# A change to a kernel

A Trainium2 kernel in Tile. Each change is traced through the code before it is run; then its result is given, and at the end why.

## The inputs

From the reference program:

~~~python
D_MODEL = 1024
BATCH = 1
SEQ = 1024
DEPTH = 1
DEC_BATCH = 8
DEC_SEQ = 8
PAST_LEN = 4096
PAGE_SIZE = 128
HEAD_DIM = 64
ATTN_W = D_MODEL // 2
CONV_W = D_MODEL // 4
POOL_W = D_MODEL - ATTN_W - CONV_W
MIX_W = ATTN_W + CONV_W + POOL_W
N_Q_HEADS = ATTN_W // HEAD_DIM
N_KV_HEADS = 2
Q_PER_KV = N_Q_HEADS // N_KV_HEADS
KV_W = N_KV_HEADS * HEAD_DIM
N_BRANCH = 3
CONV_HEADS = CONV_W // HEAD_DIM
CONV_K = 3
CONV_BUF = CONV_K - 1
POOL_WINDOWS = (2, 4, 8, 16)
POOL_GROUPS = len(POOL_WINDOWS)
POOL_GW = POOL_W // POOL_GROUPS
POOL_BUF = max(POOL_WINDOWS) - 1
CMP_BLOCK = 32
CMP_STRIDE = 16
SLC_BLOCK = 64
N_SLC = 16
WINDOW = 512
SLC_QBLOCK = 64
WIN_QBLOCK = 128
FFN_HIDDEN = -(-(8 * D_MODEL) // (3 * 256)) * 256
IN_WIDTHS = (ATTN_W,) + (KV_W,) * 6 + (N_Q_HEADS * N_BRANCH,) + (CONV_W,) * 3 + (POOL_W,)
IN_W = sum(IN_WIDTHS)
IN_SPLITS = tuple(np.cumsum(IN_WIDTHS)[:-1].tolist())
EPS = 1e-6
NEG = -1e30
FORCE = 1e4
ATTN_SCALE = HEAD_DIM ** -0.5
~~~

The reference program's inputs, by name, type and shape:

~~~text
x_prompt: float32 [1, 1024, 1024]
x_sample: float32 [8, 8, 1024]
cache_nsa_kv: float32 [1, 320, 128, 4, 2, 64]
state_win_kv: float32 [1, 8, 512, 2, 2, 64]
state_conv: float32 [1, 8, 2, 256]
state_pool: float32 [1, 8, 15, 256]
page_table: int32 [8, 32]
c_prompt: float32 [1, 1024]
c_sample: float32 [8, 1024]
norm_mix: float32 [1, 1024]
norm_ffn: float32 [1, 1024]
w_ada: float32 [1, 1024, 6144]
b_ada: float32 [1, 6144]
w_in: float32 [1, 1024, 2328]
w_out: float32 [1, 1024, 1024]
q_norm: float32 [1, 64]
k_norm: float32 [1, 3, 64]
cmp_pe: float32 [1, 2, 32, 64]
cmp_w1: float32 [1, 2, 2048, 64]
cmp_w2: float32 [1, 2, 64, 64]
conv_w: float32 [1, 3, 256]
conv_bias: float32 [1, 256]
pool_w: float32 [1, 4, 64, 64]
pool_scale: float32 [1, 256]
w_up: float32 [1, 1024, 5632]
w_down: float32 [1, 2816, 1024]
~~~

## The kernel

This version passes the check below. Parts that the changes do not touch are left out, as marked.

~~~python
from contextlib import ExitStack
import concourse.bass as bass
import concourse.tile as tile
from concourse import mybir
from concourse._compat import with_exitstack
F32 = mybir.dt.float32
F32R = mybir.dt.float32r
BF16 = mybir.dt.bfloat16
I32 = mybir.dt.int32
AF = mybir.ActivationFunctionType
OP = mybir.AluOpType
AX = mybir.AxisListType
PSUM = bass.MemoryType.PSUM
DRAM = bass.MemoryType.DRAM
P = 128
D = 1024
KT = D // P
SEQ = 1024
# ... lines 19 to 21 left out
T = SEQ + NS
CHUNKS = [(0, 384), (384, 384), (768, 320)]
HALF = 272
QUARTERS = [(HALF * c, HALF) for c in range(4)]
PRODUCTS = (4, 5, 2, 1, 3, 7, 6)
DOWN = ((1, 2), (3, 4), (5, 6), (7, 8), (0, 9), (10,))
RAW = (0, 10)
DOWN_PRODUCTS = (2, 1, 6, 7, 4, 5, 3)
STORED = {1: 0, 2: 1, 3: 2, 5: 3, 6: 4, 7: 5, 4: 6}
HID = 2816
NH = HID // P
AHEAD_W = 3
PAGES = 32
NPOOL = 320
NCMP = 255
NEG = -1e30
FORCE = 1e4
MARGIN = 1.2
AHEAD = 2000
EARLY = 3
PACE = 0.5
# ... lines 43 to 48 stand in the diff
    "yT": (P, KT, T),
    "kcvcT": (P, 2, T),
    "kskwT": (P, 2, T),
    "vtok": (9, P, 256),
    "winKV": (NB, P, 4, 256),
    "convP": (P, 2, 2),
    "convS": (P, 2, NB, 2),
    "poolP": (P, 2, 15),
    "poolS": (P, 2, NB, 15),
}
class Kernel:
    def __init__(self, ctx, tc, ins, outs):
        self.ctx, self.tc, self.nc, self.i, self.o = ctx, tc, tc.nc, ins, outs
        self.ps_ctx = None
        self.t = {"pe": 0.0, "act": 0.0, "dve": 0.0, "pool": 0.0, "dma": 0.0}
        self.table = None
        self.tasks = []
    def use(self, eng, cost, ready=0.0, table=None):
        if table is not None and table != self.table:
# ... lines 68 to 71 left out
    def spawn(self, prio, gen):
        self.tasks.append([prio if callable(prio) else lambda: prio, 0.0, gen])
    def run(self, *tasks):
        for prio, gen in tasks:
            self.spawn(prio, gen)
# ... lines 77 to 86 left out
    def hold(self, test):
        n = 0
        while not test():
            n += 1
            assert n < 100000
            yield self.t["pe"] + 0.25
# ... lines 93 to 143 left out
    def split(self, hi, lo, src, n, ready=0.0, eng="dve"):
        self.last_hi = self.nc.scalar.activation(hi, src, AF.Copy)
        r = self.use("act", 0.09 + n * 0.00084, ready)
        return self.combine(lo, src, hi.bitcast(F32), OP.subtract, n, r, eng)
# ... lines 148 to 156 left out
    def pool(self, name, side="right", **kw):
        return self.tc.tile_pool(name=name, bufs=1, side=side, reuse_waits="tile", **kw)
    def constants(self):
        nc, i = self.nc, self.i
        c = self.ctx.enter_context(self.pool("const", "left"))
        self.c = c
        self.dram = self.ctx.enter_context(self.tc.tile_pool(name="dram", bufs=1, space=DRAM))
# ... lines 164 to 167 left out
        self.pt = c.tile([1, NB * PAGES], I32, name="pt")
# ... lines 169 to 201 left out
    def pool_counts(self):
        nc, c = self.nc, self.c
        with self.pool("ctmp") as tp:
            pc = tp.tile([P, 16], F32, name="pc")
            nc.gpsimd.iota(pc, pattern=[[1, 16]], base=1, channel_multiplier=0, allow_small_or_imprecise_dtypes=True)
            pm = tp.tile([P, 2, 16], F32, name="pm")
# ... lines 208 to 210 left out
            nc.vector.reciprocal(self.pcnt, pm)
    def masks(self, c):
        nc = self.nc
        with self.pool("ctmp") as tp:
            z = tp.tile([P, P], F32, name="z")
            nc.gpsimd.memset(z, 0.0)
            def mask(out, n, pattern, base, cm, op):
                m = tp.tile([P, P], F32, name="m", bufs=3)
                nc.gpsimd.affine_select(out=m[:, :n], in_=z[:, :n], compare_op=op, fill=NEG, base=base,
                                        pattern=pattern, channel_multiplier=cm)
                nc.vector.tensor_copy(out, m[:, :n])
            self.m_slc = c.tile([P, SEQ], BF16, name="m_slc")
            nc.gpsimd.memset(self.m_slc, 0.0)
            mask(self.m_slc[:, SEQ - P:], P, [[-1, P]], 0, 1, OP.is_ge)
            self.m_edge = c.tile([P, 5 * P], BF16, name="m_edge")
            nc.gpsimd.memset(self.m_edge, 0.0)
            mask(self.m_edge[:, :P], P, [[1, P]], 0, -1, OP.is_gt)
            nc.vector.tensor_copy(self.m_edge[:, 4 * P:], self.m_slc[:, SEQ - P:])
            self.m_cmp = c.tile([P, 63], BF16, name="m_cmp")
            nc.gpsimd.memset(self.m_cmp, 0.0)
            mask(self.m_cmp[:, 55:], 8, [[-16, 8]], -15, 1, OP.is_ge)
            self.rowok = c.tile([P, 1], F32, name="rowok")
# ... lines 233 to 265 stand in the diff
        w = tp.tile([P, 8], F32, name="w")
        nc.gpsimd.iota(w, pattern=[[1, 8]], base=0, channel_multiplier=0, allow_small_or_imprecise_dtypes=True)
        self.m_win = c.tile([P, 512], BF16, name="m_win")
# ... lines 269 to 275 stand in the diff
        nc.vector.tensor_scalar(self.sel.rearrange("a p r -> a (p r)"), si.rearrange("a p b g t -> a (p b g t)"),
                                0.0, None, op0=OP.is_equal)
        hi = tp.tile([P, 8], F32, name="hi")
        for b2 in range(2):
            nc.gpsimd.iota(hi[64 * b2:64 * b2 + 64], pattern=[[-8, 8]], base=0, channel_multiplier=1,
                           allow_small_or_imprecise_dtypes=True)
        hg = tp.tile([P, 8], F32, name="hg")
        nc.vector.tensor_scalar(hg, hi, 0.0, None, op0=OP.is_ge)
        self.hind = c.tile([P, 8], F32, name="hind")
        nc.vector.scalar_tensor_tensor(self.hind, hi, 7.0, hg, op0=OP.is_le, op1=OP.mult)
    def square_sum(self, pool, ss, x, k, n, ready, width=384, eng="dve"):
        nc = self.nc
        sq = ss if k == 0 else pool.tile([P, width], F32, name="n_t", bufs=3)
        nc.scalar.activation(sq[:, :n], x, AF.Square)
        r = self.use("act", 0.09 + n * 0.00084, ready, table="silu")
        if k:
            r = self.combine(ss[:, :n], ss[:, :n], sq[:, :n], OP.add, n, r, eng)
        return r + 0.1
    def ordered(self, eng, f):
        with self.tc.issue_after(self.order[eng].ins) if eng in self.order else ExitStack():
            self.order[eng] = f()
        return self.order[eng]
    def front(self, h, np_, ap, tp):
# ... lines 299 to 303 left out
        X = lambda dst, src: self.ordered("sp", lambda: nc.sync.dma_start(dst, src))
        w = [tp.tile([P, KT, 280], F32R, name="wt_" + z) for z in ("hi", "lo")]
# ... lines 306 to 309 left out
        x = [tp.tile([P, KT, 384], F32, name="x0"),
# ... lines 311 to 315 left out
        work = lambda: np_.tile([P, 384], F32, name="n_t", bufs=2)
        size = [384, 384, SEQ - CHUNKS[2][0]]
# ... lines 318 to 347 left out
        def square(c, k):
            n = CHUNKS[c][1]
            t = ss if k == 0 else work()[:, :n]
# ... lines 351 to 353 left out
        def hi(c, k):
            A(h[c][0][:, k, :size[c]], x[c][:, k, :size[c]], AF.Copy)
        def lo(c, k):
# ... lines 357 to 360 left out
        def sums(c):
# ... lines 362 to 365 left out
            V("reciprocal", rt[c], rt[c])
# ... lines 367 to 403 left out
        for k in range(KT):
            square(0, k)
            hi(0, k)
            lo(0, k)
# ... lines 408 to 431 left out
        run(hi, 1, range(4))
        run(lo, 1, range(4))
        out(0, t0)
        run(hi, 1, range(4, 8))
        run(lo, 1, range(4, 8))
# ... lines 437 to 455 left out
        run(hi, 2, range(8))
        run(lo, 2, range(8))
# ... lines 458 to 464 left out
        v = x[2][:, :, SEQ - CHUNKS[2][0]:]
# ... lines 466 to 490 left out
        part = work()[:, 0:280]
        A(part, m[:, 0:280], AF.Copy)
        m = self.bank()
        M(m[:, 0:280], self.mean_d, part, True, True)
# ... lines 495 to 540 left out
    def gather(self, dst, name, b, p0, n, share=0):
        nc = self.nc
        E = mybir.EngineType
        for eng, et, a, m in ((nc.sync, E.SP, 0, n - share), (nc.gpsimd, E.Pool, n - share, share)):
            if m:
                _, regs = nc.values_load_multi_w_load_instructions(
                    self.pt[0:1, b * PAGES + p0 + a:b * PAGES + p0 + a + m], engines=[et], min_val=0,
                    max_val=NPOOL - 1, skip_runtime_bounds_check_because="page tables hold page numbers of the pool")
# ... lines 549 to 556 left out
    def compress(self, pool, batches, ahead):
        nc = self.nc
        last = batches[-1] * 4 + 3 + ahead
        yield from self.hold(lambda: self.tok_last)
        if not self.compressing:
            self.compressing = True
            yield from self.hold(lambda: self.w_load)
            yield from self.compress_setup(pool)
        for b in batches:
            yield from self.hold(lambda: self.post_free)
# ... lines 567 to 588 left out
            self.spawn(0, self.compress_post(pool, b, vt, pre, r))
# ... lines 590 to 605 left out
    def compress_prompt(self, pool):
        nc = self.nc
        yield from self.hold(lambda: self.cmp_done == EARLY)
        raw = self.stream_tile()
        dst = raw.rearrange("p n (v k g c) -> p v g n k c", v=2, k=KT, g=2)
        src = self.kcv[:, :, 0:SEQ].rearrange("p v (n c k q) -> p v q n k c", n=8, c=8, k=KT)
# ... lines 612 to 617 left out
        yield from self.hold(lambda: self.post_free)
# ... lines 619 to 627 left out
        self.spawn(0, self.compress_post(pool, None, vt, pre, r, 64))
    def compress_post(self, pool, b, vt, pre, r, w=256):
# ... lines 630 to 674 left out
        nc.vector.reciprocal(sq, sq)
# ... lines 676 to 682 left out
    def weights(self, pool, srcs, bufs=2, raw_bufs=2, lo_eng="dve"):
        nc = self.nc
        st = {"l": 0, "s": 0, "g": 0, "raw": {}, "hl": {}}
        def load():
            i = st["l"]
            if i < len(srcs):
                if i == 0:
                    st["hi"] = pool.tile([P, D], F32R, name="w_hi", bufs=bufs)
# ... lines 691 to 696 left out
        def split():
            i = st["s"]
            if i < len(srcs):
# ... lines 700 to 702 left out
                hi = st["hi"] if i == 0 else pool.tile([P, D], F32R, name="w_hi", bufs=bufs)
                lo = pool.tile([P, D], F32R, name="w_lo", bufs=bufs)
                r = self.split(hi, lo, t, D, at, lo_eng)
                v = lambda a: a.rearrange("p (k m) -> p k m", m=P)
                st["hl"][i] = (v(hi), v(lo), r)
# ... lines 708 to 721 left out
    def head_norm(self, pool, out, acc, n, gain, tag="b", done=None):
        nc = self.nc
        with self.tc.high_priority(offset=AHEAD):
# ... lines 725 to 728 left out
        with self.tc.high_priority(offset=AHEAD):
# ... lines 730 to 733 left out
            nc.vector.reciprocal(sq[:, :n], sq[:, :n])
# ... lines 735 to 739 left out
    def conv_steps(self, pool, j):
        nc = self.nc
        u = pool.tile([P, 2 + SEQ], F32, name="u")
# ... lines 743 to 753 left out
        def ch_(ch, acc):
            c0, n = CHUNKS[ch]
            np_ = min(n, SEQ - c0)
# ... lines 757 to 767 left out
            if ch == 2:
                nc.gpsimd.dma_start(self.o["convP"][:, j], u[:, SEQ:SEQ + 2])
# ... lines 770 to 776 left out
    def pooling_steps(self, pool, j):
# ... lines 778 to 783 left out
        L = 15 + SEQ
# ... lines 785 to 789 left out
        def step(ch, acc):
            c0, n = CHUNKS[ch]
            np_ = min(n, SEQ - c0)
# ... lines 793 to 796 left out
            if ch == 2:
                self.spawn(0, finish(r))
        def finish(r):
            nc.gpsimd.dma_start(self.o["poolP"][:, j], e[:, SEQ:SEQ + 15])
# ... lines 801 to 825 left out
            for c0, n in CHUNKS:
                m = self.bank()
                np_ = min(n, SEQ - c0)
# ... lines 829 to 831 left out
                y = pool.tile([P, 384], F32, name="py")
# ... lines 833 to 837 left out
    def input_projection(self, h):
        nc = self.nc
        zp_ = self.pool("zout", "left")
# ... lines 841 to 845 left out
        norm_, ada_, tok_ = self.pool("norm"), self.pool("ada"), self.pool("tok", "left")
# ... lines 847 to 853 left out
        zq_ = self.pool("zq", "left")
# ... lines 855 to 857 left out
        self.ada2 = self.pool("ada2", "left")
        self.ada_pool = self.ada2.__enter__()
        with self.pool("z", "left") as z:
            load, split, get = self.weights(z, [self.i["win"][ORDER.index(n)] for n in order], raw_bufs=2, bufs=2)
            def tiles(names, step):
                for nm in names:
                    w = get()
                    load()
                    for ch, (c0, n) in enumerate(CHUNKS):
                        yield max(w[2], max(self.h_at[ch]))
                        if nm in PINNED:
                            heads = self.heads
                            acc = self.project(w, h, ch, n, None, range(KT // 2))
                            yield from self.hold(lambda: self.heads > heads)
# ... lines 872 to 881 left out
            def qk(nm, ch, acc, c0, n):
# ... lines 883 to 888 left out
                self.spawn(0, self.head_norm(hn, out, acc, n, gain, done=done))
# ... lines 890 to 903 left out
            self.spawn(0.6, self.up_weights_ahead())
            self.spawn(0.5, self.late_ada())
# ... lines 906 to 908 left out
            self.spawn(lambda: 0.9 if self.octets <= PACE * (self.z_steps - z0) else 1.5, self.compress_more())
# ... lines 910 to 915 left out
            with self.pool("pooling") as pl:
                self.pooled = 0
                for j, names in ((0, ["ks"]), (1, ["kw"])):
# ... lines 919 to 921 left out
                    yield from self.hold(lambda: self.pooled > j)
            yield from self.hold(lambda: self.formed == AHEAD_W)
            yield from tiles(["q0", "q1", "q2", "q3"], qk)
            yield from self.hold(lambda: self.prompt_at and self.heads == 18 and 5 in self.ada_at)
            hn_.__exit__(None, None, None)
        self.ada2.__exit__(None, None, None)
    def up_weights_ahead(self):
# ... lines 929 to 932 left out
        slot = 0
        for j in range(AHEAD_W):
            yield from self.hold(lambda: self.z_steps >= UNIT_STEPS[j])
# ... lines 936 to 995 left out
                        nc.vector.tensor_tensor(mod[:, h, j, x], v[:, :, 0:9],
                                                bada[:, h, j, x][:, :, None].to_broadcast([P, 2, 9]), op=OP.add)
                self.give(tag, self.use("dve", 0.8, self.t["pe"]))
            if r == 4:
                nc.vector.scalar_tensor_tensor(self.s2, self.mod[:, 4], 1.0,
                                               self.norm2[:, :, None].to_broadcast([P, KT, 9]), op0=OP.add, op1=OP.mult)
            self.ada_at[r] = self.ada_at[r + 1] = self.use("dve", 0.3, self.t["pe"]) + 0.2
    def key_stacks(self):
        nc = self.nc
        for j in range(2):
            kh, kl = self.K[j]
            for a, n, src in ((64, SEQ, self.ksw[:, j, 0:SEQ]), (0, 64, self.kcp)):
                self.stacks_at = self.split(kh[:, a:a + n], kl[:, a:a + n], src, n, eng="pool" if j else "dve")
                yield max(self.t["dve"], self.t["act"]) - 1.0
    def prompt_attention(self, pool):
        units = [(j, half, br) for j in range(8) for half in range(2) for br in ("slc", "win")]
        self.acc = None
        yield self.stacks_at
        for u, (j, half, br) in enumerate(units):
# ... lines 1015 to 1021 stand in the diff
        self.qs = [pool.tile([P, 4, P], F32R, name=x, bufs=2) for x in ("qh", "ql")]
        self.split(*self.qs, self.q[:, :, j * P:(j + 1) * P], 512)
    def scores(self, pool, u, j, half, br):
        nc, qs = self.nc, self.qs
        nc_ = 8 * j + 7
        ns = (j + 1) * P
        w0 = max(0, j - 4) * P
        nw = ns - w0
        zc = self.m_cmp[:, 56 - 8 * j:56 - 8 * j + nc_]
        if br == "slc":
            kj, off = 0, (0 if j < 7 else 64)
            seg = [(1, 64 - off, ns)] + ([(0, 0, nc_)] if j < 7 else [])
            lo, hi, mask, m0 = off, 64 + ns, self.m_slc, SEQ - ns - 64
        else:
            kj, off = 1, 64 + w0
            seg = [(2, 0, nw)] + ([(0, nw, nc_)] if j == 7 else [])
            lo, hi = 64 + w0, 64 + ns
            mask, m0 = (self.m_edge, -64 - w0) if j >= 4 else (self.m_slc, SEQ - ns - 64)
        cut = [lo, hi] if hi - lo <= 512 else [lo, lo + (hi - lo + 127) // 128 * 64, hi]
        banks = []
        for a, b in zip(cut, cut[1:]):
            ka = max(a, 64)
            parts = [(0, ka - off, ka - a, b - ka, mask[:, m0 + ka:m0 + b])]
            if a == 0:
                parts.append((1, 0, 0, nc_, zc))
            banks.append(([(a, 0, b - a)], parts))
        if br == "win" and j == 7:
# ... lines 1049 to 1055 stand in the diff
            r = 2 * half + hl
            st = pool.tile([P, 2, 2, 4], F32, name="st", bufs=6)
            t = [0.0, 0.0]
            for x, (pieces, parts) in enumerate(banks):
                S = []
                for g in range(2):
                    S.append((yield from self.bank_of("S")))
                def score(g, a, p0, n, z):
                    s = slice(64 * g, 64 * g + 64)
                    return self.mm(S[g][:, p0:p0 + n], qs[z == 2][s, r], K[z == 1][s, a:a + n], z == 0, z == 2)
                self.together([lambda v=(g, *piece, z): score(*v) for piece in pieces for z in range(3) for g in (1, 0)])
                for g in range(2):
                    t[g] = self.t["pe"] + 0.1
                    for (y, col, p0, n, mk) in parts:
                        z = x if y == 0 else 0
                        self.last_evac = nc.vector.tensor_tensor_reduce(out=Pt[:, 2 * g + hl, col:col + n], in0=S[g][:, p0:p0 + n], in1=mk,
                                                       scale=-1.0, scalar=3e38, op0=OP.add, op1=OP.min,
                                                       accum_out=st[:, g, y, z:z + 1])
                        t[g] = self.use("dve", 0.07 + n * 0.00105, t[g])
                    self.give("S", t[g])
# ... lines 1076 to 1078 left out
            for y, (b, col, n) in enumerate(seg):
                sy = st[:, :, y]
                for g in range(2):
                    Ps = Pt[:, 2 * g + hl, col:col + n]
                    nc.scalar.activation(Ps, Ps, AF.Exp, scale=-1.0, bias=sy[:, g, 0:1], accum_out=sy[:, g, 1:2])
                    ta = self.use("act", 0.14 + n * 0.00042, t[g] + 0.1, table="exp")
                nc.vector.reciprocal(sy[:, :, 2:3], sy[:, :, 1:2])
# ... lines 1086 to 1090 left out
                for g in range(2):
                    Ps = Pt[:, 2 * g + hl, col:col + n]
# ... lines 1093 to 1098 left out
        self.spawn(0, self.values(pool, u, j, half, br, Pt, seg, ready + 1.2))
    def values(self, pool, u, j, half, br, Pt, seg, ready):
        nc = self.nc
        w0 = max(0, j - 4)
        tiles = []
# ... lines 1104 to 1112 left out
        yield from self.hold(lambda: self.v_done == u)
        if br == "slc":
# ... lines 1115 to 1118 left out
        def pv():
            pt, _, some = q.pop(0)
            self.together([lambda x=x, n=n, v=v, col=col, g=g: self.mm(
                A[64 * g:64 * g + 64, 0:256], v[g], pt[:n, x, 2 * g:2 * g + 2],
                br == "slc" and col == tiles[0][0], br == "win" and col == last)
                for x, (col, n, v) in enumerate(some) for g in range(2)])
        full = [v for v in tiles if v[1] == P]
        for some in [full[x:x + 2] for x in range(0, len(full), 2)] + [[v] for v in tiles if v[1] < P]:
            pt = pool.tile([P, 2, 4, P], F32, name="pt", bufs=2)
            k, n = len(some), some[0][1]
            if n < P:
                tr = yield from self.bank_of("S")
                self.together([lambda h=h: self.tr(tr[:n, h * P:(h + 1) * P], Pt[:, h, some[0][0]:some[0][0] + n])
# ... lines 1132 to 1134 left out
            else:
# ... lines 1136 to 1138 left out
                self.together([lambda x=x, h=h, z=z: self.tr(
                    tr[z][:, 256 * x + 64 * h:256 * x + 64 * h + 64],
                    Pt[64 * z:64 * z + 64, h, some[x][0]:some[x][0] + P], self.ident[64 * z:64 * z + 64, 64 * z:64 * z + 64])
# ... lines 1142 to 1154 left out
        if br == "win":
# ... lines 1156 to 1159 left out
        self.v_done = u + 1
    def sample_setup(self, pool):
# ... lines 1162 to 1164 left out
        for g in range(2):
            s = slice(64 * g, 64 * g + 64)
            nc.vector.tensor_copy(
                self.qb[s].rearrange("p b (g r t) -> p g b r t", g=2, r=4)[:, g],
                self.q[s, :, SEQ:].rearrange("p r (b t) -> p b r t", t=NT))
        self.kn = pool.tile([P, 2, 64], F32, name="kn")
        nc.vector.tensor_copy(self.kn, self.ksw[:, :, SEQ:])
# ... lines 1172 to 1174 left out
    def sample_select(self, pool, p, st):
        nc = self.nc
        part = pool.tile([P, 12, P], F32, name="part", bufs=2)
        nm = pool.tile([P, 12], F32, name="nm", bufs=2)
        den = pool.tile([P, 12], F32, name="den", bufs=2)
        st.update(part=part, nm=nm, den=den)
        kv = []
        yield from self.hold(lambda: self.cmp_done >= 2 * p + 2 and self.selected == p)
        for b2 in range(2):
            t = pool.tile([P, 2, 256], F32, name="kvc", bufs=2)
# ... lines 1185 to 1187 left out
        S = yield from self.bank_of("S")
# ... lines 1189 to 1195 left out
        pc = pool.tile([P, 257], F32, name="pc")
# ... lines 1197 to 1203 left out
        for j, x in enumerate((8, 10)):
            nc.scalar.activation(sn[:, j], sn[:, j], AF.Exp, scale=-1.0, bias=nm[:, x:x + 1], accum_out=den[:, x:x + 1])
        nc.vector.reciprocal(m0[:, 1:2], m0[:, 1:2])
# ... lines 1207 to 1233 left out
        gr = pool.tile([P, 3], F32, name="gr", bufs=2)
        nc.vector.tensor_reduce(gr, ga, axis=AX.X, op=OP.add)
        st["gr"] = gr
# ... lines 1237 to 1255 left out
        nc.scalar.activation(part[:, 11], o[:, 0:P], AF.Copy)
# ... lines 1257 to 1262 left out
        nc.vector.tensor_copy(part[:, 8:11:2], o[:, 0:256].rearrange("p (h c) -> p h c", h=2))
# ... lines 1264 to 1288 left out
    def sample_attention(self, pool):
        nc = self.nc
        self.loads = {}
        self.unit_free = ["unit"] * 2
        self.stream_left = True
        self.unit_next = 0
        self.sample_load(pool)
        sts = [{} for _ in range(4)]
        self.spawn(1, self.sample_select(pool, 0, sts[0]))
        for u in range(36):
            p, x = divmod(u, 9)
            st = sts[p]
            if x == 0 and p < 3:
                if p > 0:
                    yield from self.hold(lambda: self.combined >= p)
                self.spawn(1, self.sample_select(pool, p + 1, sts[p + 1]))
            yield from self.hold(lambda: "at" in st and u in self.loads and self.u_done >= u - 1)
            kv, at, src = self.loads.pop(u)
            yield max(at, st["at"])
            S = yield from self.bank_of("S")
            for b2 in range(2):
                self.mm(S[self.rows(b2), 0:512], self.qb[:, 2 * p + b2], kv[:, b2, :, 0:P], True, True)
            e = pool.tile([P, 512], F32, name="e", bufs=2)
            nx = x if x < 8 else 9
            v = lambda a: a.rearrange("p (j k) -> p j k", k=64)
            if x < 8:
                i1 = st["bias"][:, 8 * x:8 * x + 8][:, :, None].to_broadcast([P, 8, 64])
                nc.vector.tensor_tensor_reduce(out=v(e), in0=v(S[:, 0:512]), in1=i1, scale=-1.0, scalar=3e38,
                                               op0=OP.add, op1=OP.min, accum_out=st["nm"][:, nx:nx + 1])
            else:
                nc.vector.tensor_tensor_reduce(out=e, in0=S[:, 0:512], in1=self.m_win, scale=-1.0, scalar=3e38,
                                               op0=OP.add, op1=OP.min, accum_out=st["nm"][:, nx:nx + 1])
            t = self.use("dve", 0.63, self.t["pe"] + 0.1)
            self.give("S", t)
            nc.scalar.activation(e, e, AF.Exp, scale=-1.0, bias=st["nm"][:, nx:nx + 1],
                                 accum_out=st["den"][:, nx:nx + 1])
            t = self.use("act", 0.36, t + 0.1, table="exp")
            self.spawn(2, self.sample_values(pool, u, st, kv, e, nx, t + 0.2, src))
            yield 0.0
    def sample_values(self, pool, u, st, kv, e, nx, ready, src):
        yield ready
        tr = yield from self.bank_of("S")
        for t in range(4):
            self.tr(tr[:, t * P:(t + 1) * P], e[:, t * P:(t + 1) * P])
        pt = pool.tile([P, 512], F32, name="spt", bufs=2)
        r = self.evac(pt, tr, 512)
        self.give("S", r)
        yield r
        o = yield from self.bank_of("a")
        for t in range(4):
            for b2 in range(2):
                self.mm(o[self.rows(b2), 0:P], pt[:, t * P + 64 * b2:t * P + 64 * b2 + 64], kv[:, b2, t, P:2 * P],
                        t == 0, t == 3)
        self.give("a", self.evac(st["part"][:, nx], o[:, 0:P], P))
        self.unit_free.append(src)
        self.sample_load(pool)
# ... lines 1345 to 1372 stand in the diff
            yield r
            tr = yield from self.bank_of("S")
            self.sample_store(p, tr, o, pool.tile([P, 4, 2, NT], F32, name="smo", bufs=2))
            self.give("S", self.t["dve"])
        self.combined = p + 1
    def sample_store(self, p, tr, o, mo):
        nc = self.nc
        self.tr(tr[:, 0:P], o)
        for g in range(2):
            s = slice(64 * g, 64 * g + 64)
            nc.vector.tensor_copy(
                mo[s].rearrange("p r b t -> p b r t"),
                tr[s, 0:P].rearrange("p (b g r t) -> p g b r t", b=2, g=2, r=4)[:, g])
        self.use("dve", 0.4, self.t["pe"])
        (nc.sync if p < 3 else nc.gpsimd).dma_start(self.mix_d[:, 0:4, SEQ + 16 * p:SEQ + 16 * p + 16],
                                                    mo.rearrange("p r b t -> p r (b t)"))
    def attention(self, ap, kp_, opened):
        yield from self.key_stacks()
        self.margin = 2.4
        self.query_parts(ap, 0)
        self.masks(ap)
        self.use("dve", 1.0)
        with self.tc.issue_after(self.last_scale.ins):
            self.sample_setup(ap)
        kp_.__exit__(None, None, None)
# ... lines 1398 to 1414 stand in the diff
        self.mix0 = []
        for k in range(0, KT, 2):
            t = self.pair()
            self.nc.sync.dma_start(t, self.mix_d[:, k:k + 2, 0:HALF])
            self.mix0.append((0, k, t, self.use("dma", 0.8, self.t["pe"]) + 2.2))
    def residual(self, out, acc, m, c0, n, gate, x, pool):
        nc = self.nc
        np_ = min(n, SEQ - c0)
        nc.vector.scalar_tensor_tensor(out[:, :np_], acc[:, :np_], gate[:, m, 0:1], x[:, :np_], op0=OP.mult, op1=OP.add)
        if np_ < n:
            r = lambda a: a[:, np_:n].rearrange("p (b t) -> p b t", t=NT)
            tmp = pool.tile([P, NB, NT], F32, name="r_t", bufs=2)
            nc.vector.tensor_tensor(tmp, r(acc), gate[:, m, 1:9][:, :, None].to_broadcast([P, NB, NT]), op=OP.mult)
            nc.vector.tensor_tensor(r(out), r(x), tmp, op=OP.add)
        return self.use("dve", 0.13 + np_ * 0.00104 + (0.27 if np_ < n else 0), self.t["pe"] + 0.1)
    def pair(self, x=None):
        if x is None:
            x, self.pairs = self.pairs % 4, self.pairs + 1
        return self.base.tile([P, 2, HALF], F32, name=f"pair{x}")
# ... lines 1434 to 1439 left out
    def piece(self, pool, src, ready, eng="dve", names=("w_hi", "w_lo"), bufs=9):
        hi = pool.tile([P, 512], F32R, name=names[0], bufs=bufs)
        lo = pool.tile([P, 512], F32R, name=names[1], bufs=bufs)
        v = (lambda a: a) if len(src.shape) == 2 else self.halves
        r = self.split(v(hi), v(lo), src, 512, ready, eng)
        return hi, lo, r
# ... lines 1446 to 1449 left out
    def output_projection(self, wp, pool, nt, x1, opened):
# ... lines 1451 to 1474 left out
        def mix(n=1):
            for _ in range(n):
                c, k0, t, at = mx.pop(0)
                with self.tc.issue_after(self.w_hi.ins) if c else ExitStack():
                    for k in range(2):
                        hi = pool.tile([P, HALF], F32R, name="mh", bufs=17)
                        lo = pool.tile([P, HALF], F32R, name="ml", bufs=17)
                        r = self.split(hi, lo, t[:, k], HALF, at)
                        parts[c, k0 + k] = (hi, lo, r)
# ... lines 1484 to 1494 left out
            for c, k in xq[:n]:
                dst, src = x1["load"](c, k)
                with self.tc.issue_after(self.last_hi.ins) if c else ExitStack():
                    nc.scalar.dma_start(dst, src)
            del xq[:n]
        x_load(4)
        for cs in groups:
            ss = {c: nt.tile([P, HALF], F32, name="n_ss", bufs=2) for c in cs}
            for m in range(KT):
                w = ws.pop(0)
                load()
                for c in cs:
                    yield max(w[0][2], parts[c, 0][2])
                    acc = self.bank()
                    wk = [[self.halves(a)[:, k % 4] for a in w[k // 4][:2]] for k in range(KT)]
                    if c == m == 0:
                        for x, y in ((0, 0), (1, 0), (0, 1)):
                            for k in range(KT):
                                done = self.mm(acc[:, :HALF], wk[k][x], parts[c, k][y], x == y == k == 0, y == 1 and k == KT - 1)
# ... lines 1514 to 1520 stand in the diff
                        split()
                    xv = x1["at"](c, m)
                    r = self.residual(xv, acc[:, :HALF], m, c * HALF, HALF, self.mod[:, 2], xv, nt)
                    nc.sync.dma_start(self.x1_d[:, m, c * HALF:c * HALF + HALF], xv)
                    r = self.square_sum(nt, ss[c], xv, m, HALF, r, HALF, None)
                    if m == KT - 1:
                        self.spawn(0, self.late_norm(nt, c, x1, ss[c], r + 1.0))
                x_load(X.get((cs[0], m), 0))
                for _ in range(FETCH.get((cs[0], m), 0)):
                    fetch()
                mix(MIX.get((cs[0], m), 0))
    def late_norm(self, nt, ch, x1, ss, ready):
        nc = self.nc
        c0, n = QUARTERS[ch]
        np_ = min(n, SEQ - c0)
        yield ready
        yield from self.hold(lambda: ch < 2 or self.products >= 3 * (ch - 2) + 1)
        m = yield from self.bank_of("b")
        self.mm(m[:, :n], self.mean_d, ss, True, True)
# ... lines 1540 to 1543 left out
        nc.vector.reciprocal(rs, rs)
# ... lines 1545 to 1561 left out
    def operands(self, pool, nt, p, i, x1, H):
        if p:
            hi, lo = [pool.tile([P, 7, HALF], F32R, name=f"b_{x}{i}") for x in ("hi", "lo")]
            hi, lo = [[a[:, y] for y in range(7)] for a in (hi, lo)]
        else:
            if i == 0:
                self.first = [[pool.tile([P, 4, HALF], F32R, name=f"b_{x}{y}") for x in ("hi", "lo")] for y in range(7)]
            hi, lo = [[self.first[y][x][:, i] for y in range(7)] for x in range(2)]
        at = [self.h2_at[2 * p + c, i + 4 * h] for h in range(2) for c in range(2)]
# ... lines 1571 to 1575 left out
        H[p, i] = (hi, lo)
        for y, x in enumerate(PRODUCTS):
# ... lines 1578 to 1581 left out
            self.op_at[p] = self.split(hi[y], lo[y], t, HALF, r)
# ... lines 1583 to 1611 left out
    def up(self, fp, j, p, W, H, step):
# ... lines 1613 to 1616 left out
        for y, x in enumerate(PRODUCTS):
# ... lines 1618 to 1634 left out
            elif x == 5:
# ... lines 1636 to 1638 left out
            elif x == 1:
# ... lines 1640 to 1642 left out
            elif x == 3:
# ... lines 1644 to 1648 left out
            elif x == 7:
# ... lines 1650 to 1656 left out
            elif x == 6:
# ... lines 1658 to 1663 left out
    def down_operands(self, pool, j, p, g, r):
# ... lines 1665 to 1676 left out
        def parts(src, x0):
            src = T[src] if isinstance(src, str) else src
            n = src.shape[1]
            if j == NH - 1 or j == NH - 2 or j < 2 and p == 0:
                dst = self.g_r[:, p, x0:x0 + n, RAW.index(j // 2)]
# ... lines 1682 to 1688 left out
            self.stores.append((self.steps + 1, self.g_d[:, p, x0:x0 + n, j // 2], t[:, 0:n].bitcast(F32)))
# ... lines 1690 to 1699 left out
    def ffn(self, wp, fp, H, state, ahead):
# ... lines 1701 to 1718 left out
        yield from self.hold(lambda: state["p0"])
        for n, (j, ps) in enumerate(runs):
# ... lines 1721 to 1723 left out
            for z, p in enumerate(ps):
                if p:
                    yield from self.hold(lambda: state["p1"])
# ... lines 1727 to 1747 left out
    def down_gate(self, out, acc, m, c):
        nc = self.nc
        n = min(HALF, SEQ - c * HALF)
# ... lines 1751 to 1754 left out
    def down_plan(self):
# ... lines 1756 to 1770 left out
        def form(x, e):
# ... lines 1772 to 1775 left out
            elif x == 7:
# ... lines 1777 to 1779 left out
            for z in range(q):
# ... lines 1781 to 1789 left out
                hi, lo = [pool.tile([P, 512], F32R, name=nm, bufs=bufs) for nm in names]
                if x == 7:
                    self.nc.scalar.activation(hi, w, AF.Copy, scale=-1.0)
                    at = self.use("act", 0.52, at)
                    self.nc.vector.scalar_tensor_tensor(lo, w, -1.0, hi.bitcast(F32), op0=OP.mult, op1=OP.subtract)
                    self.use("dve", 0.6, at)
                else:
                    self.split(hi, lo, w, 512, at)
                self.d_w[x, 2 * e + z] = hi, lo
# ... lines 1799 to 1848 left out
        for at, c, h in ((1, 0, 0), (6, 2, 0), (38, 1, 0), (40, 3, 0), (58, 1, 1), (60, 3, 1), (82, 0, 1), (84, 2, 1)):
# ... lines 1850 to 1852 left out
    def x1_back(self, c, h):
        n = min(HALF, SEQ - c * HALF)
# ... lines 1855 to 1859 left out
    def down_run(self, dp):
# ... lines 1861 to 1867 left out
        n3 = SEQ - 3 * HALF
# ... lines 1869 to 1885 left out
        for f, (x, p) in enumerate(self.d_phases):
# ... lines 1887 to 1902 left out
            for k in range(11):
# ... lines 1904 to 1907 left out
                if f == 1 and k == 5:
                    nc.gpsimd.memset(x2[3][:, :, n3:], 0.0)
                    nc.scalar.dma_start(xs, self.x1_d[:, :, SEQ:])
# ... lines 1911 to 1913 left out
    def tail(self):
# ... lines 1915 to 1920 left out
        wt_ = self.pool("wts", "left")
# ... lines 1922 to 1940 left out
        def first_pair():
            yield from self.hold(lambda: self.n2_done >= 2)
# ... lines 1943 to 1946 left out
        self.spawn(0.5, first_pair())
        with self.pool("out", "left") as op:
            yield from self.output_projection(wp, op, nt, x1, None)
        f_ = self.pool("ffn", "left")
        fp = f_.__enter__()
        p1_ = []
        def second_pair():
            yield from self.hold(lambda: self.n2_done >= 4 and state["p0"])
            for i in range(4):
                p1_.append(self.pool(f"p1{i}", "left"))
# ... lines 1957 to 1960 left out
            p1_.append(self.pool("gs", "left"))
            self.gs = p1_[-1].__enter__()
            state["p1"] = True
        self.spawn(0.5, second_pair())
        self.down_plan()
        opened = []
        def close():
            p0_.__exit__(None, None, None)
            opened.append(self.pool("down_g"))
            self.dg = opened[0].__enter__()
# ... lines 1971 to 1973 left out
                self.down_pump(at)
                yield
        self.down_first = down_first()
        yield from self.ffn(wp, fp, H, state, 3)
        for _ in self.down_first:
            pass
        for q in reversed(p1_):
            q.__exit__(None, None, None)
        f_.__exit__(None, None, None)
        with self.pool("down", "left") as dp:
            yield from self.down_run(dp)
        opened[0].__exit__(None, None, None)
        wt_.__exit__(None, None, None)
    def build(self):
        nc = self.nc
        self.ada_at = {}
        self.margin = MARGIN
        self.h_at = [[0.0] * KT for _ in CHUNKS]
        self.s_free = [0.0, 0.0]
# ... lines 1993 to 1998 stand in the diff
        self.raw = {}
        self.octets = self.z_steps = 0
        self.cmp_done = self.heads = self.v_done = self.u_done = 0
        self.w_load = None
        self.tok_last = None
        self.constants()
        self.base = self.ctx.enter_context(self.pool("base", "left"))
        self.pairs = 0
        self.co = self.base.tile([P, P], F32, name="co3")
        self.smo = self.base.tile([P, 4, 2, NT], F32, name="smo3")
        st_ = self.pool("stream", "left")
        self.stream = st_.__enter__()
        cp_ = self.pool("cmp", "left")
        self.cp = cp = cp_.__enter__()
        kp_ = self.pool("kv")
        kp = kp_.__enter__()
        self.kv = kp.tile([P, 4, T], F32, name="kv_")
        self.ksw, self.kcv = self.kv[:, 0:2], self.kv[:, 2:4]
        self.kcp = kp.tile([P, 64], F32, name="kcp")
# ... lines 2018 to 2033 left out
        with self.pool("att", "left") as ap:
            self.K = [[ap.tile([P, 64 + SEQ], F32R, name=f"k{x}{j}") for x in "hl"] for j in range(2)]
            E = mybir.EngineType
            with ExitStack() as opened, self.tc.manual_schedule(engines={E.PE}):
                self.run((0, self.attention(ap, kp_, opened)), (3, self.sample(opened, cp, range(EARLY, NB))))
# ... lines 2039 to 2076 left out
    tiles = [np.concatenate([hq[r], hq[4 + r]], 1) for r in range(4)]
# ... lines 2078 to 2123 left out
def unlayout(r):
# ... lines 2125 to 2129 left out
    vt = np.concatenate([r["vtok"][:8].reshape(SEQ, 256), r["vtok"][8, 64:]], 0)
# ... lines 2131 to 2135 left out
    ws = np.concatenate([old, win[SEQ:].reshape(NB, NT, 2, 2, 64)], 1)
    conv_s = r["convS"].transpose(2, 3, 1, 0).reshape(NB, 2, 256)
    pool_s = r["poolS"].transpose(2, 3, 1, 0).reshape(NB, 15, 256)
    return (
        c(y[:SEQ][None]),
        c(y[SEQ:].reshape(NB, NT, D)),
        c(kv[:SEQ][None, None]),
        c(kv[SEQ:].reshape(NB, NT, 4, 2, 64)[None]),
        c(win[SEQ - 512:SEQ][None, None]),
# ... lines 2145 to 2166 left out
~~~

## The check

Each version is built for the chip and then run in the instruction-level simulator with its race detector on. The run must end, and the outputs must be finite and agree with the reference within bounds. A version can fail by a data race, a semaphore race, a deadlock, NaN or inf, wrong values, a read of memory that it has not written, or a refusal by the build. The simulator fills memory that was never written with NaN and refuses most reads of bytes that still belong to an earlier tile. Tile gives a tile its slot at its first write; tiles of one tag take their slots in the order in which the code first writes them, while other ready work may be reordered; a deadlock over slots is found when the kernel is built. The race detector takes semaphore waits and drains, with what follows from them, as order. Queue order serves between TensorE's matmuls and transposes, except in the row-tile case below; on another engine it does not order a compute instruction's write after an earlier compute instruction's read, whatever the distance. It also counts as data races, when nothing orders them, two engines on one PSUM bank and 32-partition quadrant, reads included; two matmuls from different row tiles of one tiling mode into one bank and quadrant; and two Pool instructions in which different Q7 cores both read or both write the same 16 partitions, the cores being counted from each operand's start partition. A wait on an engine's compute instruction covers its earlier compute instructions. Most reads of SBUF or PSUM bytes last written under another tensor's name are refused, padding included.

## Change 1, to the kernel above

~~~diff
--- before.py
+++ after.py
@@ -43,6 +43,7 @@
 UNIT_STEPS = (1, 12, 21)
 LATE_UNITS = 34
 PINNED = ("q3",)
+BRANCHES = ((0, 9), (9, 11))
 EPS = 1e-6
 ORDER = ["q0", "q1", "q2", "q3", "ks", "kw", "kc", "vc", "cg0", "ch0", "bg0", "cg1", "ch1", "bg1", "p0", "p1"]
 OUT_SHAPES = {
@@ -233,33 +234,34 @@
             nc.gpsimd.memset(self.rowok, 1.0)
             nc.gpsimd.affine_select(out=self.rowok, in_=self.rowok, compare_op=OP.is_ge, fill=0.0, base=-31,
                                     pattern=[[0, 1]], channel_multiplier=1)
-    def constants3(self, c):
+    def constants3(self, c, work):
         nc = self.nc
         tp = c
+        wide = lambda n, dt=F32: work.tile([P, 512], F32, name="e", bufs=2)[:, 0:n].bitcast(dt)
         ti = tp.tile([P, 1], I32, name="ti")
         nc.gpsimd.iota(ti, pattern=[[0, 1]], base=0, channel_multiplier=1)
         t7 = tp.tile([P, 1], I32, name="t7")
         nc.vector.tensor_scalar(t7, ti, 7, None, op0=OP.bitwise_and)
         tv = tp.tile([P, 1], F32, name="tv")
         nc.vector.tensor_copy(tv, t7)
-        di = tp.tile([P, P], I32, name="di")
+        di = wide(P, I32)
         nc.gpsimd.iota(di, pattern=[[1, P]], base=P, channel_multiplier=-1)
-        d7 = tp.tile([P, P], I32, name="d7")
+        d7 = di
         nc.vector.tensor_scalar(d7, di, 7, None, op0=OP.bitwise_and)
-        eq = tp.tile([P, P], F32, name="eq")
+        eq = wide(P)
         nc.vector.tensor_scalar(eq, d7, 0.0, None, op0=OP.is_equal)
         self.rsum = c.tile([P, P], F32, name="rsum")
         nc.gpsimd.memset(self.rsum, 0.0)
         for q in range(4):
             s = slice(32 * q, 32 * q + 32)
             nc.vector.tensor_copy(self.rsum[s, s], eq[s, s])
-        a = tp.tile([P, 4, 64], F32, name="a")
+        a = wide(256).rearrange("p (j k) -> p j k", k=64)
         for b2 in range(2):
             nc.gpsimd.iota(a[64 * b2:64 * b2 + 64], pattern=[[-16, 4], [1, 64]], base=-8 * b2,
                            channel_multiplier=0, allow_small_or_imprecise_dtypes=True)
-        ge = tp.tile([P, 4, 64], F32, name="ge")
+        ge = wide(256).rearrange("p (j k) -> p j k", k=64)
         nc.vector.tensor_scalar(ge, a, 0.0, None, op0=OP.is_ge)
-        ok = tp.tile([P, 4, 64], F32, name="ok")
+        ok = ge
         nc.vector.scalar_tensor_tensor(ok, a, tv[:, 0:1], ge, op0=OP.is_le, op1=OP.mult)
         self.m_new = c.tile([P, 4, 64], F32, name="m_new")
         nc.vector.tensor_scalar(self.m_new, ok, -1.0, 1e30, op0=OP.add, op1=OP.mult)
@@ -269,7 +271,7 @@
         nc.gpsimd.memset(self.m_win, 0.0)
         nc.vector.tensor_scalar(self.m_win[:, 0:8], w, tv[:, 0:1], NEG, op0=OP.is_le, op1=OP.mult)
         self.sel = c.tile([P, 4, P], F32, name="sel")
-        si = tp.tile([P, 4, 2, 8, 8], F32, name="si")
+        si = wide(512).rearrange("p (a b g t) -> p a b g t", a=4, b=2, g=8)
         for p in range(4):
             nc.gpsimd.iota(si[:, p], pattern=[[-8, 2], [0, 8], [-1, 8]], base=-64 - 16 * p,
                            channel_multiplier=1, allow_small_or_imprecise_dtypes=True)
@@ -1015,7 +1017,7 @@
             if half == 0 and br == "slc":
                 if j:
                     self.query_parts(self.query_pool, j)
-            yield from self.hold(lambda: self.v_done >= u - 1)
+            yield from self.hold(lambda: self.v_done >= u - 2)
             yield from self.scores(pool, u, j, half, br)
     def query_parts(self, pool, j):
         self.query_pool = pool
@@ -1049,7 +1051,7 @@
             n = cut[-1] - cut[-2]
             banks[-1][0].append((0, n, 64))
             banks[-1][1].append((1, nw, n, nc_, zc))
-        Pt = pool.tile([P, 4, SEQ], F32, name="P", bufs=2)
+        Pt = pool.tile([P, 4, SEQ], F32, name="P", bufs=2) if br == "slc" else pool.tile([P, 4, 704], F32, name="Pw")
         ready = 0.0
         K = self.K[kj]
         for hl in range(2):
@@ -1345,28 +1347,33 @@
         self.u_done += 1
         if u % 9 == 8:
             yield from self.hold(lambda: self.u_done >= u + 1)
-            yield from self.sample_combine(pool, st, u // 9)
-    def sample_combine(self, pool, st, p):
+            yield from self.sample_combine(pool, st, u // 9, BRANCHES if u < 35 else BRANCHES[1:])
+        elif u == 34:
+            yield from self.sample_combine(pool, st, 3, BRANCHES[:1])
+    def sample_combine(self, pool, st, p, br):
         nc = self.nc
         nm, den, part, gr = st["nm"], st["den"], st["part"], st["gr"]
         w = pool.tile([P, 12], F32, name="cw", bufs=2)
         ds_ = pool.tile([P, 4], F32, name="cs", bufs=2)
         dd = pool.tile([P, 12], F32, name="cd", bufs=2)
-        br = ((0, 9), (9, 11))
+        n = len(br)
+        x0 = 1 if br[0][0] else 0
         for x, (a, b) in enumerate(br):
             nc.vector.tensor_reduce(ds_[:, x:x + 1], nm[:, a:b], axis=AX.X, op=OP.min)
         for x, (a, b) in enumerate(br):
             nc.scalar.activation(w[:, a:b], nm[:, a:b], AF.Exp, scale=-1.0, bias=ds_[:, x:x + 1])
-        nc.vector.tensor_tensor(dd[:, 0:11], w[:, 0:11], den[:, 0:11], op=OP.mult)
+        lo, hi = br[0][0], br[-1][1]
+        nc.vector.tensor_tensor(dd[:, lo:hi], w[:, lo:hi], den[:, lo:hi], op=OP.mult)
         for x, (a, b) in enumerate(br):
             nc.vector.tensor_reduce(ds_[:, 2 + x:3 + x], dd[:, a:b], axis=AX.X, op=OP.add)
-        nc.vector.reciprocal(ds_[:, 2:4], ds_[:, 2:4])
-        nc.vector.tensor_tensor(ds_[:, 2:4], ds_[:, 2:4], gr[:, 1:3], op=OP.mult)
+        nc.vector.reciprocal(ds_[:, 2:2 + n], ds_[:, 2:2 + n])
+        nc.vector.tensor_tensor(ds_[:, 2:2 + n], ds_[:, 2:2 + n], gr[:, 1 + x0:1 + x0 + n], op=OP.mult)
         for x, (a, b) in enumerate(br):
             nc.vector.tensor_scalar(w[:, a:b], w[:, a:b], ds_[:, 2 + x:3 + x], None, op0=OP.mult)
         o = pool.tile([P, P], F32, name="co", bufs=2) if p < 3 else self.co
-        nc.vector.tensor_scalar(o, part[:, 11], gr[:, 0:1], None, op0=OP.mult)
-        for c in range(11) if p < 3 else (8, 10, 0, 1, 2, 3, 4, 5, 6, 7, 9):
+        if lo == 0:
+            nc.vector.tensor_scalar(o, part[:, 11], gr[:, 0:1], None, op0=OP.mult)
+        for c in range(lo, hi) if p < 3 else [c for c in (8, 10, 0, 1, 2, 3, 4, 5, 6, 7, 9) if lo <= c < hi]:
             nc.vector.scalar_tensor_tensor(o, part[:, c], w[:, c:c + 1], o, op0=OP.mult, op1=OP.add)
         r = self.use("dve", 4.0, self.t["pe"]) + 0.5
         if p < 3:
@@ -1398,17 +1405,18 @@
         pp = opened.enter_context(self.pool("prompt"))
         self.spawn(lambda: 1.75 + 1.0 * self.v_done / 32, self.prompt_attention(pp))
         yield from self.hold(lambda: self.scored)
+        yield from self.hold(lambda: self.sp)
         with self.tc.issue_after(self.first_evac.ins):
-            self.constants3(ap)
+            self.constants3(ap, self.sp)
         self.use("dve", 3.2)
         self.constants_done = True
     def sample(self, opened, cp, batches):
         share = lambda: 1.9 + 0.4 * (self.cmp_done - EARLY) / (NB - EARLY)
         self.spawn(share, self.compress(cp, batches, 0))
-        sp = opened.enter_context(self.pool("samp", "left"))
+        self.sp = sp = opened.enter_context(self.pool("samp", "left"))
         yield from self.hold(lambda: self.constants_done)
         yield self.t["dve"]
-        self.spawn(lambda: 2.1 + 1.1 * self.u_done / 36, self.sample_attention(sp))
+        self.spawn(lambda: 2.2 + 1.1 * self.u_done / 36, self.sample_attention(sp))
         self.spawn(1.95, self.first_mix())
     def first_mix(self):
         yield from self.hold(lambda: self.cmp_done == NB and self.v_done >= 14)
@@ -1514,7 +1522,7 @@
                     else:
                         for k in range(KT):
                             done = self.mm3(acc[:, :HALF], wk[k], parts[c, k][:2], k == 0, k == KT - 1)
-                    if c == 0 and m == 2:
+                    if c == 0 and m == 4:
                         with self.tc.issue_after(done.ins):
                             self.sample_store(3, self.bank(), self.co, self.smo)
                     if c == cs[-1]:
@@ -1993,6 +2001,7 @@
         self.stacks_at = self.prompt_at = None
         self.combined = 0
         self.scored = self.constants_done = False
+        self.sp = None
         self.n2_done = 0
         self.psum_phase("ps_a", {"S": 2, "b": 6})
         self.cmp_tags = ("b", "b")
~~~

### Trace

**Step 1. The hunks in order.**
- `BRANCHES = ((0, 9), (9, 11))`: a module constant for the two softmax branches.
- `constants3(self, c, work)`: `di`, `eq`, `a`, `ge` and `si` become views of tag `e` (`[P, 512]`, bufs=2). `d7` aliases `di`, and `ok` aliases `ge`.
- `prompt_attention`: the hold goes from `v_done >= u - 1` to `v_done >= u - 2`.
- `scores`: `slc` units keep tag `P`, bufs=2. `win` units get `Pw`, `[P, 4, 704]`, with the pool's default of one slot.
- `sample_values`, `sample_combine`: p = 3 is combined in two calls, after units 34 and 35.
- `attention`, `sample`, `build`: `self.sp` is published and awaited; the `sample_attention` priority goes from 2.1 to 2.2.
- `output_projection`: `sample_store(3, ...)` moves from m = 2 to m = 4.

**Step 2. Slots of tag `e` in `constants3`.**
First writes in code order are `di`, `eq`, `a`, `ge`, `si`, giving slots 0, 1, 0, 1, 0.
- `a` needs `di` released. Its last reader is the `is_equal` that makes `eq`, traced before `a`.
- `ge` needs `eq` released. The four `rsum` copies precede it.
- `si` needs `a` released. The `scalar_tensor_tensor` into `ok` precedes it.
- Unit 0's `e` takes slot 1 after the `m_new` operation; unit 1 takes slot 0 after the `sel` operation.

Every earlier tile's last access stands before the next first write, so this tag has no cycle.

Can the shared bytes make a Pool race? The iotas into `a[64:128]` start at partition 64, so their cores differ from those of the full-width `si` iotas over the same partitions. Between them stand DVE reads: Pool `a`, then DVE `ge` and `ok`, then the release, then Pool `si`. The waits order them. The `di` to `a` pair passes through the DVE `eq` in the same way.

**Step 3. Aliased operands.**
`tensor_scalar(d7, di, 7, ...)` has identical input and output ranges, so the partial overlap that the Trainium skill warns of on the VectorE page does not arise. `ok = ge` overwrites `in1` element for element. DVE read-after-write needs a wait, and Tile emits it. `sel` reads all 512 columns of `si`: four iotas of 2·8·8 = 128 cover them. `eq` and `a` are read only where written. This place is sound.

**Step 4. The wait on `self.sp`.**
`sample` assigns `self.sp` before its own hold on `constants_done`; `attention` waits for `sp` and then sets `constants_done`. The order is not circular. Task choice is left out, but both holds yield a later time.

**Step 5. Width of `Pw`.**
For j = 0, nw = 128. For j = 4, w0 = 0, ns = 640 and nw = 640. For j = 7, w0 = 384, ns = 1024 and nw = 640, and the compressed piece is 63 wide at column 640, ending at 703. 704 suffices. `slc` j = 6 ends at 64 + 896 = 960 in `P`, which stays 1024 wide.

Space: `Pw` adds 4·704·4 = 11264 bytes. The seven constants leave `ap`: 512·3 + 1024·3 + 2048 = 6656. The rise is 4608 bytes; the total cannot be formed.

**Step 6. The combine for p = 3.**
Unit 34 has x = 7 and nx = 7, unit 35 has x = 8 and nx = 9. The first call covers columns 0 to 8, the second 9 and 10.
- First call: n = 1, x0 = 0, `gr[:, 1:2]`, o initialised, order 8, 0..7.
- Second call: n = 1, x0 = 1, `gr[:, 2:3]`, no initialisation, order 10, 9.

These match the old order within each branch and the old gates. `self.co` is the same tile in both calls, and `w` and `dd` are read only where written.

Could unit 34 combine before unit 33 has written `part[:, 6]`? `u_done >= u - 1` lets 33 and 34 be in flight together, and the `u == 34` arm has no hold. Unit 33 is spawned earlier at equal priority, so an inversion is possible but not shown.

`combined = 4` is set one unit early; the printed waiters ask only for p ≤ 2.

**Step 7. The moved store.**
It writes `mix_d` columns 1072 to 1087, part of quarter 3. A read of quarter 3 must be traced after (0, m = 4). `FETCH` is left out, so this stays open. The `co` and `smo` tiles live in `base`, which persists.

**Step 8. The hold against the slots.**
Does `v_done >= u - 2` still cover slot reuse? `values` sets `v_done = u + 1` at its end, so `v_done >= u - 2` guarantees only that values 0..u−3 have been traced.
- Even u (`slc`), two slots of `P`: unit u takes the slot of unit u − 4, which is covered.
- Odd u (`win`), one slot of `Pw`: unit u takes the slot of unit u − 2, which is not covered.

First trips: u = 1 takes `Pw` fresh. u = 3 may start at `v_done == 1`, when values(1), the readers of the first `Pw`, may not be traced. Middle: u = 17 (j = 4) may start at v_done = 15, with values(15) outstanding. Last: u = 31 may start at 29, with values(29) outstanding. The old hold asked for u − 1, exactly enough for a slot shared at distance two.

**Step 9. Following that into the queues.**
Scores(u) puts matmuls into two `S` banks, then DVE writes `out=Pt[...]`, the first write of the new `Pw`. That write waits for the old `Pw`'s release, which needs every transpose of values(u−2). Those are TensorE instructions, and `manual_schedule(engines={E.PE})` keeps TensorE in code order.

For u = 17, values(15) has four full tiles, in two groups, each taking `S` banks and pausing for evacuation; for u = 31, values(29) has five full tiles, in three groups. In such a pause scores(u) can issue. Its code-level `give("S", t[g])` returns banks at a modelled time, although the real evacuation is blocked on `Pw`. The next score matmuls then need an `S` bank whose release is that evacuation. If they precede values(u−2)'s last transposes, the cycle closes: TensorE waits for `S`, `S` for the DVE write, that write for `Pw`, and `Pw` for transposes later on TensorE.

What could prevent it? values has priority 0 against 1.75, so it runs first whenever ready. But it starts only at `ready + 1.2`, holds for the preceding values, and yields for banks and evacuations. Early units have short scores, so values lag there. No printed line orders values(u−2) before scores(u) for odd u. The `S` count of this phase is left out; enough free banks could let the transposes through.

**Step 10. Weighing.**
The constants, the widths and the gate indices hold. Steps 6 and 7 leave small open questions. The strongest fault is the `Pw` slot: one buffer at reuse distance two behind a hold that admits distance three. It depends on the task model's timing, but the relaxed hold matters only when values lag, which is that case. The forecast is a slot deadlock found at the build, with a pass if the priority of values always traces the last transposes in time.

Verdict before the run: it deadlocks (chance of passing: 38 in 100).

### Result

The version deadlocked.

~~~text
DeadlockException: Deadlock detected!
Tile pc_8637 (needed by I-8638, InstMemset from kernel.py::1199) is waiting for a slot of tag 'pc' (without tag= or offset=, a tile's tag is its name) of pool 'samp' (bufs=1); all of that tag's slots are held by pc_7375.
Tile kvc_8578 (needed by I-8579, InstDMACopy from kernel.py::1187) is waiting for a slot of tag 'kvc' (without tag= or offset=, a tile's tag is its name) of pool 'samp' (bufs=2); all of that tag's slots are held by kvc_7226, kvc_7228.
Tile qh_7977 (needed by I-7979, InstActivation from kernel.py::146) is waiting for a slot of tag 'qh' (without tag= or offset=, a tile's tag is its name) of pool 'att' (bufs=2); all of that tag's slots are held by qh_6379, qh_7176.
Tile pair2_6674 (needed by I-6675, InstDMACopy from kernel.py::1426) is waiting for a slot of tag 'pair2' (without tag= or offset=, a tile's tag is its name) of pool 'base' (bufs=1); all of that tag's slots are held by pair2_6539.
Tile Pw_6564 (needed by I-6574, InstCustomDveAnt from kernel.py::1073) is waiting for a slot of tag 'Pw' (without tag= or offset=, a tile's tag is its name) of pool 'prompt' (bufs=1); all of that tag's slots are held by Pw_6228.
Tile bank_6643 (needed by I-6644, InstMatmult from kernel.py::119) is waiting for a slot of tag 'S' of pool 'ps_s' (bufs=6); all of that tag's slots are held by bank_6566, bank_6567, bank_6576, bank_6577, bank_6594, bank_6595.
Tile unit_6688 (needed by I-6689, InstDMACopy from kernel.py::1287) is waiting for a slot of tag 'unit' (without tag= or offset=, a tile's tag is its name) of pool 'samp' (bufs=2); all of that tag's slots are held by unit_6319, unit_6616.
If the tiles on a line above must be live at the same time, raise bufs= for their tag or give some of them another tag.
  line 2172, in kernel: with _tile.TileContext(nc, schedule_with_timeline_sim=True) as tc:
~~~

## Trying a fix

Steps 8 and 9 found this fault: Pw_6564's first write, I-6574, waits for Pw_6228 in the single slot, while bank_6643 finds all six S slots held. A repair can restore the hold at distance two for win units; a second Pw slot would cost 11264 bytes more per partition.

~~~diff
--- before.py
+++ after.py
@@ -1018,5 +1018,5 @@
                 if j:
                     self.query_parts(self.query_pool, j)
-            yield from self.hold(lambda: self.v_done >= u - 2)
+            yield from self.hold(lambda: self.v_done >= u - (2 if br == "slc" else 1))
             yield from self.scores(pool, u, j, half, br)
     def query_parts(self, pool, j):
~~~

A win unit now starts only after values(u-2), the last readers of the old Pw, stand in TensorE order; slc units keep the relaxed hold, since P is reused at distance four. No space is added. The open points are units 33 and 34 finishing out of order before the early combine, the moved store against a left-out read of quarter 3, and the unknown space total. Those remain smaller than the deadlock, so a pass is the likelier outcome. Chance of passing: 77 in 100.

The patched version passed the check.

The run confirms that the hold `v_done >= u - 1` on window units removes the deadlock; the patched version was not run on a chip. The patch cures the fault and gives up part of the change: window scores no longer start while `values(u-2)` is outstanding. A second `Pw` slot is another place to mend, but no run tested whether its 11264 bytes fit. The relaxed hold on `slc` units passed only together with the rest.

## Why change 1 failed

The deciding rule comes from the code and the message: a slot is free only after its old tile's last reader, and that reader must not sit, on an engine kept in code order, behind an instruction that waits, directly or through other slots, for the new tile's first write. Before the change, `self.v_done >= u - 1` matched the two slots of `P`, which each unit reused at distance two. The change kept distance two for window units, with one slot of `Pw`, but its hold no longer proved `values(u-2)` traced.

On a chip. The build stops while the instructions are being ordered, so no program exists and nothing reaches a chip.

The trace in hindsight. The forecast of the trace was right. Step 8 decided it: "The old hold asked for u − 1, exactly enough for a slot shared at distance two". Step 9 built the chain through the `S` banks to TensorE order, though the `S` count was left out; six did not suffice. That values lag far enough was a guess, which the result fits.

The patched version keeps the split combine, the store at `m == 4` and the single `Pw` slot. It passed, so the doubts of steps 6 and 7 did not show as failures in this check, and the space total of step 5 fitted. The pass does not show that unit 33 is ordered before the early combine by any printed line.

To carry over. When a change moves some tiles to a tag with fewer slots, or relaxes the hold before their reuse, compare the reuse distance with the last consumer that the hold proves traced. Do it especially where the old readers and the new producers share one engine kept in code order.
